# A change to a kernel

A Trainium2 kernel in raw Bass. Each change is traced through the code before it is run; then its result is given, and at the end why.

## The inputs

From the reference program:

~~~python
D_MODEL = 1024
BATCH = 1
SEQ = 1024
DEPTH = 2
DEC_BATCH = 8
DEC_SEQ = 1
PAST_LEN = 4096
PAGE_SIZE = 128
MIX_W = D_MODEL
MLA_V = 128
MLA_W = D_MODEL // 2
MLA_HEADS = MLA_W // MLA_V
MLA_NOPE = 128
MLA_ROPE = 64
MLA_QK = MLA_NOPE + MLA_ROPE
Q_LORA = (3 * D_MODEL) // 8
KV_LORA = D_MODEL // 4
ROPE_THETA = 10000.0
ATTN_SCALE = MLA_QK ** -0.5
Q_BLOCK = 128
RWKV_W = D_MODEL // 4
RWKV_HEAD = 64
RWKV_HEADS = RWKV_W // RWKV_HEAD
DECAY_LORA = 64
ICLR_LORA = 64
SHIFT_W = 3 * RWKV_W + DECAY_LORA + ICLR_LORA
GN_EPS = 64e-5
GM_W = D_MODEL // 4
GM_GROUPS = 4
GM_GROUP_W = GM_W // GM_GROUPS
CHUNK = 128
IN_SPLITS = (Q_LORA, KV_LORA, MLA_ROPE, MLA_W, SHIFT_W, RWKV_W, GM_W, GM_W, GM_W)
IN_W = Q_LORA + KV_LORA + MLA_ROPE + MLA_W + SHIFT_W + RWKV_W + 3 * GM_W
RMS_EPS = 1e-6
kernel_name = "hybrid_mla_rwkv7_gmlp_step"
F32 = jnp.float32
~~~

The reference program's inputs, by name, type and shape:

~~~text
x_prompt: float32 [1, 1024, 1024]
x_sample: float32 [8, 1, 1024]
c_prompt: float32 [1, 1024]
c_sample: float32 [8, 1024]
cache_ckv: float32 [2, 320, 128, 256]
cache_kpe: float32 [2, 320, 128, 64]
page_table: int32 [8, 32]
state_wkv: float32 [2, 8, 4, 64, 64]
state_shift: float32 [2, 8, 896]
w_ada: float32 [2, 1024, 3072]
b_ada: float32 [2, 3072]
norm_pre_g: float32 [2, 1024]
norm_post_g: float32 [2, 1024]
w_in: float32 [2, 1024, 3136]
q_norm_g: float32 [2, 384]
kv_norm_g: float32 [2, 256]
w_uq: float32 [2, 384, 4, 192]
w_uk: float32 [2, 256, 4, 128]
w_uv: float32 [2, 256, 4, 128]
rw_mu: float32 [2, 896]
rw_w0: float32 [2, 256]
rw_w_decay_up: float32 [2, 64, 256]
rw_a0: float32 [2, 256]
rw_w_a_up: float32 [2, 64, 256]
rw_k_k: float32 [2, 256]
rw_k_a: float32 [2, 256]
rw_r_k: float32 [2, 4, 64]
rw_lnx_g: float32 [2, 256]
rw_lnx_b: float32 [2, 256]
gm_ln_g: float32 [2, 256]
gm_ln_b: float32 [2, 256]
gm_w_s: float32 [2, 4, 128, 128]
gm_b_s: float32 [2, 4, 128]
w_out: float32 [2, 1024, 1024]
~~~

## The kernel

This version passes the check below. Parts that the changes do not touch are left out, as marked.

~~~python
import itertools
from contextlib import ExitStack
import numpy as np
import concourse.bass as bass
from concourse import mybir
F32 = mybir.dt.float32
I32 = mybir.dt.int32
ALU = mybir.AluOpType
ACT = mybir.ActivationFunctionType
AX = mybir.AxisListType
P = 128
D = 1024
KT = D // P
S = 1024
# ... lines 15 to 18 left out
H = 4
# ... lines 20 to 23 left out
SCALE = float(192) ** -0.5
# ... lines 25 to 33 left out
LEVELS = 5
HC = 64
NCH = S // HC
NCONST = C_ROPE + 9 * 96
BLOCKS = ([(f"q{i}", i * 128, 128) for i in range(3)]
          + [(f"g{i}", 704 + i * 128, 128) for i in range(4)]
          + [(f"gv{i}", 2624 + i * 128, 128) for i in (1, 0)]
          + [(f"rw{i}", 1216 + i * 128, 128) for i in range(7)]
# ... lines 42 to 45 left out
def constants():
# ... lines 47 to 57 left out
    for n in range(LEVELS):
# ... lines 59 to 78 left out
def bass_hybrid_trunk(nc, a):
    with ExitStack() as ctx:
# ... lines 81 to 83 left out
        def sem(name):
            s = ctx.enter_context(nc.semaphore(name))
            sems.append(s)
            return s
# ... lines 88 to 90 left out
        RB = sb("RB", [P, 25792])
# ... lines 92 to 94 left out
        CST = sb("CST", [P, NCONST])
# ... lines 96 to 108 left out
        qps = sb("qps", [P, NS, H])
        olat = sb("olat", [P, 2, H, NS])
        knt = sb("knt", [P, 3, NS])
        ecol = sb("ecol", [P, 2, NCH])
# ... lines 113 to 143 left out
        with nc.Block() as block:
            @block.sync
            def _(sp):
# ... lines 147 to 151 left out
            def _(dve):
# ... lines 153 to 155 left out
            def _(act):
# ... lines 157 to 159 left out
        with nc.Fori(0, DEPTH) as layer:
# ... lines 161 to 186 left out
            with nc.Block() as block:
                @block.sync
                def _(sp):
# ... lines 190 to 198 left out
                def _(pe):
# ... lines 200 to 230 left out
                def _(pool):
# ... lines 232 to 234 left out
                def _(dve):
# ... lines 236 to 251 left out
                    for r in range(2):
                        m = (4, 2)[r]
                        dve.tensor_tensor(modT[:, 16 * r:16 * r + 4 * m, :].rearrange("p (c j) x -> p c j x", j=4),
                                          PB[:, 6 * r, :].rearrange("p (j c x) -> p c j x", j=4, c=4)[:, 0:m, :, 0:9],
                                          vec[:, 16 * r:16 * r + 4 * m].rearrange("p (c j) -> p c j", j=4).unsqueeze(3).broadcast_to([P, m, 4, 9]), ALU.add)
                    dve.drain()
                    dve.scalar_tensor_tensor(sc1[:], modT[:, 8:16, :], 1.0,
                                             vec[:, V_PRE:V_PRE + 8].unsqueeze(2).broadcast_to([P, 8, 9]),
# ... lines 260 to 269 left out
                def _(act):
# ... lines 271 to 339 left out
            sv_io = sem("sv_io")
# ... lines 341 to 344 left out
            def load(sp, q):
                regs = [sp.alloc_register(f"page{q}_{j}") for j in range(8)]
# ... lines 347 to 367 left out
            qdup = R0[0:NS, 7 * T:7 * T + 512].rearrange("p (h w c) -> p h w c", h=H, w=2)
# ... lines 369 to 375 left out
            blkno = {n: i for i, (n, _, _) in enumerate(BLOCKS)}
# ... lines 377 to 381 left out
            JOBS = [(f"g{i}", c) for i in range(4) for c in range(3)] + [("gv", t) for t in range(9)] \
                + [("rw0", 0), ("gvs", 0), ("rw0", 1), ("rw0", 2)] + [(f"rw{i}", c) for i in range(1, 7) for c in range(3)] \
# ... lines 384 to 387 left out
            NI = NT * H
# ... lines 389 to 399 left out
            cmid, cend, e0 = (sm2[:, o:o + 2 * NCH].rearrange("p (f i) -> p f i", f=2) for o in (64, 96, 128))
# ... lines 401 to 412 left out
            plan = []
            halves = [(j, hf) for j in range(len(JOBS)) for hf in range(2)]
            halves[-3], halves[-2] = halves[-2], halves[-3]
            def feed(n):
                for _ in range(n):
                    j, hf = halves.pop(0)
                    plan.append(("F", j, hf))
                    if hf:
                        plan.append(("E", j, 0))
            def units(w):
                plan.extend(("U", w, 3 * f + c) for f in range(2) for c in range(3))
            feed(18)
            plan += [("S", 0, 0), ("MX", 0, 0), ("MX", 1, 0)]
            feed(6)
            plan += [("EX", 0, 0), ("EX", 1, 0), ("NO", 0, 0), ("NO", 1, 0)]
            left = len(halves) - 36
            for u in range(NU):
                share = [left * (4 * u + i + 1) // (4 * NU) - left * (4 * u + i) // (4 * NU) for i in range(4)]
                m = 2 * u + 2
                if m < NI:
                    plan += [("S", u + 1, 0), ("MX", m, 0), ("MX", m + 1, 0)]
                for e in range(2):
                    feed(share[e])
                    order = [("EX", m + e, 0), ("T", 2 * u + e, 0)]
                    plan += [x for x in (order if u + 1 < NSM else order[::-1]) if x[0] == "T" or m < NI]
                    if m < NI:
                        plan.append(("NO", m + e, 0))
                feed(share[2])
                plan.append(("PV", u, 0))
                if 10 <= u < 13:
                    plan.append(("VN", u - 10, 0))
                feed(share[3])
            plan += [("mix", 6, 0), ("mix", 2, 0), ("mix", 3, 0), ("kg", 0, 0), ("kg", 1, 0)]
            feed(6)
            plan += [("tanh", 0, 0), ("sq", 0, 0), ("sq", 1, 0)]
            feed(2)
            units("w")
            plan += [("mix", 0, 0), ("mix", 1, 0)]
            feed(2)
            units("ss")
            plan += [("ld", 0, 0)]
            feed(2)
            units("a")
            plan += [("ex", 0, 0), ("ex", 0, 1), ("ld", 1, 0)]
            feed(2)
            plan += [("ex", 1, 0), ("ex", 1, 1), ("mix", 4, 0), ("mix", 5, 0), ("kr", 0, 0), ("kr", 1, 0)]
            feed(2)
            plan += [("uk", f, c) for f in range(2) for c in range(3)]
            feed(8)
            plan += [("rh", 0, 0), ("rh", 1, 0)]
            units("bo")
            plan += [("silu", 0, 0), ("silu", 1, 0), ("fac", 0, 0), ("fac", 1, 0)]
            feed(4)
            for t in range(NT):
                feed(1)
                plan.append(("z", t, 0))
                if t == 3:
                    plan.append(("sv", 0, 0))
                if t == 6:
                    plan.append(("turn", 0, 0))
            plan.append(("zs", 0, 0))
            assert not halves
            with nc.Block() as block:
                @block.sync
                def _(sp):
                    for i in range(len(BLOCKS)):
# ... lines 479 to 494 left out
                        if i == 2:
# ... lines 496 to 502 left out
                            sp.dma_start(kvg, a["kv_norm_g"][lay].broadcast_to([P, KVL])).then_inc(s_w, 16)
                            sp.dma_start(lng, a["gm_ln_g"][lay].broadcast_to([P, 256])).then_inc(s_w, 16)
                            sp.dma_start(lnb[:], a["gm_ln_b"][lay].broadcast_to([P, 256])).then_inc(s_w, 16)
                            for f in range(2):
                                for g in range(2):
                                    sp.dma_start(bsB[g * 64:(g + 1) * 64, f, :],
                                                 a["gm_b_s"][lay, 2 * f + g].broadcast_to([64, P])).then_inc(s_w, 16)
# ... lines 510 to 526 left out
                    sp.dma_start(a["scr"][0:4].rearrange("v b c -> b v c"), svlo.rearrange("b (v c) -> b v c", v=4)).then_inc(sv_io, 16)
                    sp.dma_start(a["scr"][4:6].rearrange("v b c -> b v c"), svhi.rearrange("b (v c) -> b v c", v=2)).then_inc(sv_io, 16)
# ... lines 529 to 533 left out
                def _(pe):
# ... lines 535 to 622 left out
                    for h in range(H):
# ... lines 624 to 631 left out
                    for r in range(2):
                        for h in range(H):
# ... lines 634 to 637 left out
                    for h in range(H):
                        mm = pe.transpose(smlbank("qps", 0)[:, h * 8:h * 8 + 8], qdup[:, h].rearrange("p w c -> p (w c)"), ident[0:NS, 0:NS])
                    mm.then_inc(sm_full, 1)
                    def query_columns():
# ... lines 642 to 644 left out
                        B = smlbank("q4", 0)
                        for q in range(4):
                            for c in range(4):
                                pe.matmul(B[32 * c:32 * c + 32, q * 64:(q + 1) * 64], ident[:, 32 * q:32 * q + 32], qa,
                                          start=True, stop=True, skip_group_check=True)
                        for w in range(2):
                            pe.matmul(B[0:32, 320:328], qabs[:, w, :], knt[:, w, :], start=(w == 0), stop=False, skip_group_check=True)
                        pe.matmul(B[0:32, 320:328], qk, knt[0:64, 2, :], start=False, stop=True, skip_group_check=True)
                        for w in range(2):
                            for c in range(4):
                                mm = pe.matmul(B[32 * c:32 * c + 32, 256 + 32 * w:288 + 32 * w], ident[0:64, 32 * w:32 * w + 32], qk,
# ... lines 656 to 782 left out
                    for what, n, x in plan:
# ... lines 784 to 800 left out
                def _(act):
# ... lines 802 to 814 left out
                    for h in range(H):
                        full(f"qn{h}")
                        act.activation(qT[:, h, :].rearrange("p (c t) -> p c t", c=3), bigbank(f"qn{h}"), ACT.Identity).then_inc(big_free, 1)
                    for h in range(H):
# ... lines 819 to 821 left out
                    def leave(j):
# ... lines 823 to 829 left out
                        if n[:2] == "rw":
# ... lines 831 to 871 left out
                    def chunk_factors(f, part):
# ... lines 873 to 879 left out
                        act.activation(ecol[:, f, :], cend[:, f, :], ACT.Exp, scale=-KAPPA)
                        act.drain()
                    for what, n, x in plan:
# ... lines 883 to 906 left out
                def _(pool):
# ... lines 908 to 936 left out
                    for o, j in enumerate(MIX):
                        if o >= 2:
                            pool.wait_ge(mx_done, o - 1)
                        pool.tensor_tensor(DT[:, o % 2, 0:S], pT[:, j, 0:S], pT[:, j, 1:S + 1], ALU.subtract)
                        pool.tensor_tensor(DT[:, o % 2, S:T], shs[:, j, :], pT[:, j, S + 1:T + 1], ALU.subtract).then_inc(df_done, 1)
# ... lines 942 to 954 left out
                def _(dve):
# ... lines 956 to 976 left out
                    dve.tensor_tensor(wsT[:], wsT[:], CST[:, C_IU:C_IU + P].unsqueeze(1).broadcast_to([P, 4, P]), ALU.mult).then_inc(ws_done, 1)
                    def rotate(t):
# ... lines 979 to 982 left out
                        x = smlbank("qp", t)[0:n, 0:256].rearrange("p (h w c) -> p h w c", h=H, w=2)
                        A = qtmp[0:n, t % 2, 0].rearrange("p (h w c) -> p h w c", h=H, w=2)
                        B = qtmp[0:n, t % 2, 1].rearrange("p (h w c) -> p h w c", h=H, w=2)
                        r = rope[0:n, t, :]
                        for w in range(2):
                            dve.tensor_tensor(A[:, :, w], x[:, :, w], r[:, 0:32].unsqueeze(1).broadcast_to([n, H, 32]), ALU.mult)
                        dve.tensor_tensor(B[:, :, 0], x[:, :, 1], r[:, 32:64].unsqueeze(1).broadcast_to([n, H, 32]), ALU.mult)
                        dve.tensor_tensor(B[:, :, 1], x[:, :, 0], r[:, 64:96].unsqueeze(1).broadcast_to([n, H, 32]), ALU.mult).then_inc(sm_free, 1)
                        dve.drain()
                        dve.tensor_tensor(qtmp[0:n, t % 2, 0], qtmp[0:n, t % 2, 0], qtmp[0:n, t % 2, 1], ALU.add).then_inc(qr_done, 1)
                        if t == 8:
                            dve.drain()
                            for w in range(2):
                                dve.tensor_copy(qdup[:, :, w], qtmp[0:n, 0, 0].rearrange("p (h c) -> p h c", h=H))
# ... lines 997 to 1016 left out
                    dve.tensor_scalar(scq, rq[:, 0:8], SCALE, None, ALU.mult)
                    dve.tensor_scalar(nscq, rq[:, 0:8], -SCALE, None, ALU.mult)
# ... lines 1019 to 1026 left out
                    dve.tensor_tensor(qT[:, :, S:T], qT[:, :, S:T], rqs.unsqueeze(1).broadcast_to([P, H, NS]), ALU.mult).then_inc(qs_done, 1)
                    full("qabs", 0)
                    dve.tensor_copy(qabs[:].rearrange("p r (b h) -> p r h b", h=H),
                                    smlbank("qabs", 0)[:, 0:64].rearrange("p (r h b) -> p r h b", r=2, h=H)).then_inc(sm_free, 1)
                    full("qps", 0)
                    dve.tensor_tensor(qps[:].rearrange("p b h -> p h b"), smlbank("qps", 0)[:, 0:32].rearrange("p (h b) -> p h b", h=H),
                                      rqs.unsqueeze(1).broadcast_to([P, H, NS]), ALU.mult).then_inc(sm_free, 1)
                    for t in range(8):
                        if t == 2:
                            full("q4", 0)
                            B = smlbank("q4", 0)
                            dve.tensor_copy(Q4[:, 0:8].rearrange("p (r q) m -> p q r m", r=2), B[:, 0:256].rearrange("p (q r m) -> p q r m", q=4, r=2))
                            dve.tensor_copy(Q4[:, 8:10], B[:, 256:320].rearrange("p (w m) -> p w m", w=2))
                            dve.tensor_tensor(knx, B[0:32, 320:328], m8[0:32], ALU.mult).then_inc(sm_free, 1)
                            dve.drain()
                            dve.tensor_reduce(kn, knx, AX.X, ALU.add)
# ... lines 1043 to 1063 left out
                    def rows_normal(g):
                        dve.wait_ge(pw_done, 3)
                        for t in range(3 * g, 3 * g + 3):
                            last = dve.tensor_scalar(vraw[:, t, :], vraw[:, t, :], mv[:, t, 0:1], rv[:, t:t + 1], ALU.subtract, ALU.mult)
                        if g == 2:
                            last.then_inc(vn_dve, 1)
                    def maxima(n):
# ... lines 1071 to 1076 left out
                        dve.tensor_reduce(mxr[:, n:n + 1], src, AX.X, ALU.max)
# ... lines 1078 to 1126 left out
                    def factored(f):
# ... lines 1128 to 1133 left out
                        dve.tensor_tensor(kk3[:, :, 0:1], kk3[:, :, 0:1], e0[:, f, :].unsqueeze(2), ALU.mult)
                    def log_decay(f):
                        x = X[:, f, 0:S].rearrange("p (i t) -> p i t", t=HC)
                        dve.wait_ge(rr_done, 3 + 3 * f)
                        for i in range(NCH):
                            dve.tensor_tensor_scan(x[:, i, :], ones[:, 0:HC], x[:, i, :], 0.0, ALU.mult, ALU.add)
                        dve.drain()
                        dve.tensor_copy(cmid[:, f, :].unsqueeze(2), x[:, :, HC // 2 - 1:HC // 2])
                        dve.drain()
                        dve.tensor_tensor(cend[:, f, :].unsqueeze(2), x[:, :, HC - 1:HC], cmid[:, f, :].unsqueeze(2), ALU.subtract)
                        dve.drain()
                        dve.tensor_tensor(cend[:, f, 0:NCH - 1], cend[:, f, 0:NCH - 1], cmid[:, f, 1:NCH], ALU.add)
                        dve.tensor_tensor(x, x, cmid[:, f, :].unsqueeze(2).broadcast_to([P, NCH, HC]), ALU.subtract).then_inc(cm_done, 1)
# ... lines 1147 to 1160 left out
                    for what, n, x in plan:
                        if what == "E":
                            leave(n)
                        elif what == "MX":
                            maxima(n)
                        elif what == "NO":
                            normalise(n)
                        elif what == "VN":
                            rows_normal(n)
                        elif what == "PV":
                            gated(n)
                        elif what == "mix":
                            mix(n)
                        elif what == "kg":
                            key_gain(n)
                        elif what == "ld":
                            log_decay(n)
                        elif what == "kr":
                            key_rate(n)
                        elif what == "uk":
                            unit_key(n, x)
                        elif what == "U" and n == "bo":
                            bonus(x // 3, x % 3)
                        elif what == "rh":
                            received(n)
                        elif what == "fac":
                            factored(n)
                        elif what == "z":
                            mixing(n)
                        elif what == "zs":
                            sample_rows()
                        elif what == "turn":
                            dve.wait_ge(pg_in[0], 128)
                            dve.wait_ge(pg_in[1], 128)
                            pages = RB[:, HB[0]:HB[0] + 2 * QW].rearrange("p (s c) -> p s c", c=KW)
                            dve.transpose(WUQ[:, 0:1024].rearrange("p (n j c) -> p j n c", n=2, j=16),
                                          pages[:, :, RP:RP + 64].rearrange("p j (n c) -> p j n c", n=2)).then_inc(kt_done, 1)
            s_gs = sem("s_gs")
            s_kn = sem("s_kn")
            pg_free = sem("pg_free")
            kt_used = sem("kt_used")
            nm_done = sem("nm_done")
            xe_done = sem("xe_done")
            pp_full = sem("pp_full")
            pp_done = sem("pp_done")
            ol_full = sem("ol_full")
            cb_full = sem("cb_full")
            cb_done = sem("cb_done")
            cb_exp = sem("cb_exp")
            os_ready = sem("os_ready")
            os_full = sem("os_full")
# ... lines 1212 to 1217 stand in the diff
            x_done = sem("x_done")
            y_full = sem("y_full")
            ty_done = sem("ty_done")
            ak_full = sem("ak_full")
            ak_done = sem("ak_done")
            ta_full = sem("ta_full")
            ta_done = sem("ta_done")
            tb_full = sem("tb_full")
            tb_done = sem("tb_done")
            z_full = sem("z_full")
            z_done = sem("z_done")
            uu_full = sem("uu_full")
            uu_done = sem("uu_done")
            hh_full = sem("hh_full")
            st_done = sem("st_done")
            oo_full = sem("oo_full")
            oo_done = sem("oo_done")
            so_done = sem("so_done")
            po_done = sem("po_done")
            blk = lambda x, r, c: x.rearrange("p (d r c) -> p d r c", d=4, r=r, c=c)
            AK = [blk(R1[:, o:o + 512], 2, HC) for o in (0, 512)]
            TOK = [R1[:, o:o + 768].rearrange("p (v d c) -> p v d c", v=3, d=4) for o in (1024, 1792)]
            AbT = [R1[:, o:o + 256].rearrange("p (d c) -> p d c", d=4) for o in (2560, 2816)]
            Tt = [R1[:, o:o + 256].rearrange("p (d c) -> p d c", d=4) for o in (3072, 3328)]
            S0 = R1[:, 3584:4096].rearrange("p (i f v) -> p i f v", i=4, f=2)
            Bm = RB[:, 15448:16088].rearrange("p (n d c) -> p n d c", n=LEVELS, d=4)
            Tm, Tc, XX, Lo = (RB[:, o:o + P].rearrange("p (d c) -> p d c", d=4) for o in (16088, 16216, 16344, 16472))
            Zs, Sg = (RB[:, o:o + P].rearrange("p (f v) -> p f v", f=2) for o in (16600, 16728))
            Bc = RB[:, 19456:19584].rearrange("p (d c) -> p d c", d=4)
            PT = RB[:, 16856:17368].rearrange("p (s m) -> p s m", s=4)
            ssv, stm = (RB[:, o:o + 1024].rearrange("p (v k) -> p v k", k=64) for o in (17368, 18392))
            i32, i64, mk, e0c, e1c, n8 = (CST[:, o:o + w] for o, w in (
                (C_I32, 32), (C_I64, 64), (C_MK, 128), (C_E0, 1), (C_E1, 1), (C_N8, NS)))
            lev = CST[:, C_LEV:C_LEV + LEVELS * 32].rearrange("p (n c) -> p n c", n=LEVELS)
            t6 = 6 * (T + 1)
            svk = R4[:, t6:t6 + 320].rearrange("p (j k) -> p j k", k=64)
            svv, sva, svo = (R4[:, t6 + o:t6 + o + 16] for o in (320, 336, 352))
            gsum = wsT[:, 0, :]
            knB = bsB[0:32].rearrange("p f c -> p (f c)")
            KTr = WUQ[:, 0:2048].rearrange("p (n j c) -> p n j c", n=4, j=16)
            osb = WUQ[:, 0:256]
            nU = WUQ[:, 2048:2304].rearrange("p (c f v) -> p c f v", c=2, f=2)
            mx16, L16, mxm = (sm2[:, o:o + 16] for o in (0, 16, 32))
            Lo2, mxo, fw, gl2, w2 = (sm2[:, o:o + 2] for o in (48, 50, 52, 54, 56))
            m1, nM, gl, rw, nmb = (sm2[:, o:o + 1] for o in (58, 59, 60, 61, 62))
            eo, we = (sm2[0:32, o:o + 1] for o in (64, 65))
            mxa, mxb = sm2[:, 74:75], sm2[:, 75:76]
            gm1, g128 = wsT[0:1, 2, 0:32], wsT[0:1, 1, :]
            sc_ = lambda h: PB[:, 2 * (h % 2):2 * (h % 2) + 2, 0:256]
# ... lines 1267 to 1270 left out
            STEPS = ["MA", "Z0", "X1", "U0", "Y1", "H0", "X2", "Z1", "Y2", "U1", "X3", "H1", "Y3", "OO",
                     "X4", "AK", "Y4", "TA", "X5", "Y5", "TB"]
            chain = ("Z", "U", "H", "O")
            plan = []
            for h in range(NH):
                mine = [("rw", n) for n in (STEPS[0:11] if h % 2 == 0 else STEPS[11:])]
                for rb in range(0, NB, 2):
                    plan += [(h, "S", rb), (h, "S", rb + 1)]
                    if rb == 2 and h:
                        plan.append((h - 1, "PT", 0))
                    if rb == 4 and h:
                        plan.append((h - 1, "PV", 0))
                    if rb < 8:
                        plan += [(h // 2, *mine.pop(0)), (h // 2, *mine.pop(0))]
                rest = [(h // 2, *x) for x in mine]
                plan += rest[:1] + [(h, "MX", 0)] + rest[1:] + [(h, "EX", 0)]
            plan += [(NH - 1, "PT", 0), (NS, "rw", "Z0"), (NH - 1, "PV", 0), (0, "FC", 1), (NS, "rw", "U0"), (0, "FC", 2), (NS, "rw", "H0"),
                     (0, "FC", 3), (NS, "rw", "Z1"), (0, "FC", 4), (NS, "rw", "U1"), (0, "FC", 5), (NS, "rw", "H1"), (0, "FC", 6),
                     (NS, "rw", "OO")]
            with nc.Block() as block:
                @block.sync
                def _(sp):
                    load(sp, 3)
                    sp.dma_start(gsum, a["gsum"]).then_inc(s_gs, 16)
                    sp.wait_ge(sv_io, 32)
                    for q in range(4):
                        sp.dma_start(svk[bass.ds(q, 32, step=4)], a["scr"][0:5].rearrange("v b (h k) -> (b h) v k", k=64)).then_inc(sv_io, 16)
                    sp.dma_start(svv, a["scr"][5].rearrange("b (m c) -> (b m) c", c=16)).then_inc(sv_io, 16)
                    sp.dma_start(ssv.rearrange("p v k -> p (v k)"), dram("state_wkv")).then_inc(sv_io, 16)
                    for q in range(4, 2 * NH):
# ... lines 1301 to 1303 left out
                        if q == 5:
                            for b in range(NS):
                                sp.dma_start(knB[4 * b:4 * b + 4], a["ckv"][lay, S + b:S + b + 1].rearrange("l p c -> (l p) c").broadcast_to([4, KVL])).then_inc(s_kn, 16)
                    sp.wait_ge(so_done, 1)
                    sp.dma_start(dram("wkv_s"), ssv.rearrange("p v k -> p (v k)")).then_inc(sv_io, 16)
                    sp.wait_ge(so_done, 2)
                    sp.dma_start(a["scr"][0].rearrange("b (m c) -> (b m) c", c=16), svo).then_inc(sv_io, 16)
                    sp.wait_ge(st_done, NCH + 1)
                    sp.dma_start(dram("wkv_p"), S0[:, NCH % 4]).then_inc(sv_io, 16)
                    sp.wait_ge(sv_io, 16 * 11)
                @block.tensor
                def _(pe):
                    qp = [slice(32 * q, 32 * q + 32) for q in range(4)]
                    heads = [(d, d // 2, d % 2, w) for d in range(4) for w in range(2)]
                    def prepare(p, n):
                        B = PB[:, 5, :].rearrange("p (v d c) -> p v d c", v=2, d=4)
                        B32 = PB[:, 5, 0:P].rearrange("p (d c) -> p d c", d=4)
                        B6 = PB[:, 6, :].rearrange("p (d r c) -> p d r c", d=4, r=2)
                        at = lambda c, lo=0, w=HC: slice(p * P + c * HC + lo, p * P + c * HC + lo + w)
                        at1 = lambda c: slice(p * P + c * HC + 1, p * P + c * HC + HC + 1)
                        if n == "MA":
                            if p >= 1:
                                pe.wait_ge(ty_done, p)
                            for d, c, f, w in heads:
                                mm = pe.matmul(B[hp[w], :, d, :], A2[hp[w], f, at(c)], A13[hp[w], bass.ds(0, 2, step=2), f, at(c)],
# ... lines 1329 to 1349 left out
                        elif n == "X5":
                            pe.wait_ge(tm_done, LEVELS * p + LEVELS)
# ... lines 1352 to 1357 left out
                        elif n == "Y5":
                            pe.wait_ge(x_done, LEVELS * p + LEVELS)
# ... lines 1360 to 1366 left out
                        elif n[0] == "X":
                            lv = int(n[1])
                            pe.wait_ge(tm_done, LEVELS * p + lv)
                            if lv == 1:
                                pe.wait_ge(lo_done, p + 1)
                            elif lv == 2:
                                pe.wait_ge(bm_done, p + 1)
                            for d in range(4):
                                for q in range(4):
                                    mm = pe.matmul(B32[qp[q], d, :], Bm[qp[q], lv, d, :], Tm[qp[q], d, :],
                                                   start=True, stop=True, skip_group_check=True, tile_position=(32 * q, 32 * q))
                            mm.then_inc(x_full, 1)
                        elif n[0] == "Y":
                            pe.wait_ge(x_done, LEVELS * p + int(n[1]))
# ... lines 1381 to 1385 left out
                    def follow(p, n):
                        B = PB[:, 6, 0:P].rearrange("p (f v) -> p f v", f=2)
# ... lines 1388 to 1392 left out
                        if n[0] == "Z":
                            pe.wait_ge(ta_done, p + 1)
                            pe.wait_ge(tb_done, p + 1)
                            pe.wait_ge(st_done, i + 1)
                            for f in range(2):
                                for w in range(2):
                                    pe.matmul(B[hp[w], f, :], AK[k][hp[w], 2 * c + f, 0, :], vt[hp[w], 2 * c + f, :],
                                              start=True, stop=False, skip_group_check=True)
                                for w in range(2):
                                    mm = pe.matmul(B[hp[w], f, :], A1[hp[w], f, i * HC:(i + 1) * HC], S0[hp[w], i % 4, f, :],
                                                   start=False, stop=True, skip_group_check=True)
                            mm.then_inc(z_full, 1)
                        elif n[0] == "U":
                            pe.wait_ge(ty_done, p + 1)
                            pe.wait_ge(z_done, i + 1)
                            for f in range(2):
                                for w in range(2):
                                    mm = pe.matmul(B[hp[w], f, :], Tt[k][hp[w], 2 * c + f, :], Zs[hp[w], f, :],
                                                   start=True, stop=True, skip_group_check=True)
                            mm.then_inc(uu_full, 1)
                        elif n[0] == "H":
                            pe.wait_ge(uu_done, i + 1)
                            for d, f in ((2 * c, 0), (2 * c + 1, 1)):
                                for w in range(2):
                                    pe.matmul(B[hp[w], f, :], kt[hp[w], d, :], vt[hp[w], d, :], start=True, stop=False, skip_group_check=True)
                                for w in range(2):
                                    mm = pe.matmul(B[hp[w], f, :], bt[hp[w], d, :], nU[hp[w], c, f, :], start=False, stop=True, skip_group_check=True)
                            mm.then_inc(hh_full, 1)
                        elif n == "OO":
                            pe.wait_ge(st_done, 2 * p + 3)
                            for c, f in ((0, 0), (0, 1), (1, 0), (1, 1)):
# ... lines 1424 to 1428 left out
                                for w in range(2):
                                    mm = pe.matmul(BO[hp[w], f, c, :], S0[hp[w], i % 4, f, :], A3[hp[w], f, i * HC:(i + 1) * HC],
                                                   start=False, stop=True, skip_group_check=True)
                            mm.then_inc(oo_full, 1)
                    for h, what, g in plan:
                        if what == "rw" and g[0] in chain:
                            if h >= 1:
                                follow(h - 1, g)
                        elif what == "rw":
# ... lines 1438 to 1492 left out
                def _(act):
                    def prepare(p, n):
                        k = p % 2
                        B = PB[:, 5, :].rearrange("p (v d c) -> p v d c", v=2, d=4)
                        B32 = PB[:, 5, 0:P].rearrange("p (d c) -> p d c", d=4)
                        if n == "MA":
                            act.wait_ge(ma_full, p + 1)
                            act.wait_ge(ab_done, p + 1)
                            for w in range(2):
                                op = act.activation(Lo[64 * w:64 * w + 32], B[64 * w:64 * w + 32, 0, :, 32:64], ACT.Identity, scale=-1.0)
# ... lines 1503 to 1517 left out
                        elif n == "Y5":
                            act.wait_ge(y_full, LEVELS * p + LEVELS)
                            act.activation(Tt[k][:, :, 32:64], B32, ACT.Identity)
                            act.activation(Tt[k][:, :, 0:32], Tc, ACT.Identity, scale=e0c).then_inc(ty_done, 1)
                        elif n[0] == "X":
                            act.wait_ge(x_full, LEVELS * p + int(n[1]))
                            act.activation(XX, B32, ACT.Identity).then_inc(x_done, 1)
                    def follow(p, n):
                        if n[0] == "Z":
                            i = 2 * p + int(n[1])
                            act.wait_ge(z_full, i + 1)
                            act.activation(Zs, PB[:, 6, 0:P].rearrange("p (f v) -> p f v", f=2), ACT.Identity).then_inc(z_done, 1)
                        elif n[0] == "U":
                            c = int(n[1])
                            act.wait_ge(uu_full, 2 * p + c + 1)
                            act.activation(nU[:, c], PB[:, 6, 0:P].rearrange("p (f v) -> p f v", f=2), ACT.Identity, scale=-1.0).then_inc(uu_done, 1)
                        elif n == "OO":
                            act.wait_ge(oo_full, p + 1)
                            act.activation(A3[:, :, p * P:(p + 1) * P], PB[:, 6, 0:2 * P].rearrange("p (f t) -> p f t", f=2), ACT.Identity).then_inc(oo_done, 1)
                    for h, what, g in plan:
                        if what == "rw" and g[0] in chain:
                            if h >= 1:
                                follow(h - 1, g)
                        elif what == "rw":
                            prepare(h, g)
                        elif what == "EX":
                            act.wait_ge(nm_done, h + 1)
                            if h:
                                act.wait_ge(pp_full, h)
                            act.activation(prb.rearrange("p (s q c) -> p q s c", s=8, q=2), sc_(h).rearrange("p q (s c) -> p q s c", s=8),
                                           ACT.Exp, bias=nmb, scale=SCALE, accum_out=L16[:, h:h + 1]).then_inc(xe_done, 1)
                        elif what == "PT":
                            act.wait_ge(pp_full, h + 1)
                            if h:
                                act.wait_ge(pg_free, 2 * h)
                            t4 = PB[:, 4, :].rearrange("p (s w m) -> p s w m", s=4, w=2)
                            for w in range(2):
                                for e in range(2):
                                    op = act.activation(PT[hp[w], :, e * 64:(e + 1) * 64], t4[hp[e], :, w, :], ACT.Identity)
                            op.then_inc(pp_done, 1)
                        elif what == "FC" and g == 3:
                            act.wait_ge(cb_done, 3)
                            act.activation(fw, mxo, ACT.Exp, bias=nM, scale=SCALE)
                            act.activation(eo, kn, ACT.Exp, bias=nM[0:32], scale=SCALE).then_inc(cb_exp, 1)
                @block.gpsimd
                def _(pool):
                    steps = itertools.count(1)
                    def then_next(op):
                        op.then_inc(po_done, 1)
                        pool.wait_ge(po_done, next(steps))
                    def rowsum(to):
                        w = 32
# ... lines 1570 to 1590 stand in the diff
                        h, rb = i // 5, 2 * (i % 5)
                        if i >= 2:
                            dve.wait_ge(kt_used, i - 1)
                        if rb == 0:
                            for q in (2 * h, 2 * h + 1):
                                dve.wait_ge(pg_in[q % QS], 128 * (q // QS + 1))
                        pages = RB[:, HB[h % 3]:HB[h % 3] + 2 * QW].rearrange("p (s c) -> p s c", c=KW)
                        o = 2 * (i % 2)
                        dve.transpose(KTr[:, o:o + 2].rearrange("p n j c -> p j n c"),
                                      pages[:, :, fcol(rb):fcol(rb) + 64].rearrange("p j (n c) -> p j n c", n=2)).then_inc(kt_done, 1)
# ... lines 1601 to 1609 stand in the diff
                        if n == "MA":
# ... lines 1611 to 1625 stand in the diff
                                              mk.rearrange("p (r c) -> p r c", r=2).unsqueeze(1).broadcast_to([P, 4, 2, HC]), ALU.mult).then_inc(ak_done, 1)
                        elif n[0] == "Y" and n != "Y5":
                            dve.wait_ge(y_full, LEVELS * p + int(n[1]))
                            dve.tensor_tensor(Tm, Tm, PB[:, 5, 0:P].rearrange("p (d c) -> p d c", d=4), ALU.add)
                            dve.drain()
                            dve.transpose(Tc.rearrange("p d c -> p (d c)"), Tm.rearrange("p d c -> p (d c)")).then_inc(tm_done, 1)
                    def follow(p, n):
                        B = PB[:, 6, 0:P].rearrange("p (f v) -> p f v", f=2)
# ... lines 1634 to 1645 stand in the diff
                                follow(h - 1, g)
                        elif what == "rw":
                            prepare(h, g)
                        elif what == "S":
                            if g % 2 == 0 and 5 * h + g // 2 + 1 < 5 * NH:
                                turn(5 * h + g // 2 + 1)
                        elif what == "MX":
                            dve.wait_ge(kt_used, 5 * (h + 1))
                            dve.tensor_reduce(mxa, sc_(h), AX.XY, ALU.max)
                            dve.drain()
                            dve.tensor_copy(mxb[0:64], mxa[64:128])
                            dve.tensor_copy(mxb[64:128], mxa[0:64])
                            dve.drain()
                            dve.tensor_tensor(mx16[:, h:h + 1], mxa, mxb, ALU.max)
                            dve.drain()
                            dve.tensor_scalar(nmb, mx16[:, h:h + 1], -SCALE, n8[:, h // 2:h // 2 + 1], ALU.mult, ALU.add).then_inc(nm_done, 1)
                        elif what == "FC" and g == 1:
                            dve.wait_ge(xe_done, NH)
                            dve.tensor_tensor(mxm.rearrange("p (b f) -> p b f", f=2), mx16.rearrange("p (b f) -> p b f", f=2),
                                              m8.unsqueeze(2).broadcast_to([P, NS, 2]), ALU.mult)
                            dve.tensor_reduce(Lo2, L16.rearrange("p (b f) -> p f b", f=2), AX.X, ALU.add)
                            dve.drain()
                            dve.tensor_reduce(mxo, mxm.rearrange("p (b f) -> p f b", f=2), AX.X, ALU.add)
                            dve.drain()
                            dve.tensor_tensor(m1, mxo[:, 0:1], mxo[:, 1:2], ALU.max)
                            dve.drain()
                            dve.tensor_tensor(m1[0:32], m1[0:32], kn, ALU.max).then_inc(cb_done, 1)
                        elif what == "FC" and g == 2:
                            dve.wait_ge(cb_full, 1)
                            dve.tensor_reduce(gm1, PB[0:1, 4, 0:P].rearrange("p (c m) -> p m c", c=4), AX.X, ALU.max)
                            dve.drain()
                            dve.tensor_copy(g128.rearrange("p (c m) -> p c m", c=4), gm1.unsqueeze(1).broadcast_to([1, 4, 32])).then_inc(cb_done, 1)
                        elif what == "FC" and g == 3:
                            dve.wait_ge(cb_full, 2)
                            dve.tensor_scalar(nM, PB[:, 4, 256:257], -SCALE, None, ALU.mult).then_inc(cb_done, 1)
                        elif what == "FC" and g == 4:
                            dve.wait_ge(cb_exp, 1)
                            dve.tensor_tensor(gl2, Lo2, fw, ALU.mult)
                            dve.drain()
                            dve.tensor_reduce(gl, gl2, AX.X, ALU.add)
                            dve.drain()
                            dve.tensor_tensor(gl[0:32], gl[0:32], eo, ALU.add).then_inc(cb_done, 1)
                        elif what == "FC" and g == 5:
                            dve.wait_ge(cb_full, 3)
                            dve.reciprocal(rw, PB[:, 4, 258:259])
                            dve.drain()
                            dve.tensor_scalar(w2, fw, rw, None, ALU.mult)
                            dve.tensor_tensor(we, eo, rw[0:32], ALU.mult)
                            dve.drain()
                            dve.wait_ge(ol_full, 1)
                            dve.wait_ge(s_kn, 16 * NS)
                            dve.tensor_scalar(osb, PB[:, 7, 0:KVL], w2[:, 0:1], None, ALU.mult)
                            dve.drain()
                            dve.scalar_tensor_tensor(osb, PB[:, 7, KVL:2 * KVL], w2[:, 1:2], osb, ALU.mult, ALU.add)
                            dve.drain()
                            dve.scalar_tensor_tensor(osb[0:32], knB, we, osb[0:32], ALU.mult, ALU.add).then_inc(os_ready, 1)
                        elif what == "FC" and g == 6:
                            dve.wait_ge(os_full, 1)
                            dve.tensor_copy(olat[:].rearrange("p r h b -> p r b h"), PB[:, 4, 0:64].rearrange("p (r b h) -> p r b h", r=2, h=H))
            s_uv = sem("s_uv")
            s_or = sem("s_or")
            s_wo = ada_in[0:4]
            wo_in = [16 * len(range(i, KT, NADA)) + 16 for i in range(4)]
            s_x = sem("s_x")
            s_y = sem("s_y")
            gp_ready = sem("gp_ready")
            dg_full = sem("dg_full")
            dg_done = sem("dg_done")
            om_full = sem("om_full")
# ... lines 1715 to 1747 left out
            with nc.Block() as block:
                @block.sync
                def _(sp):
# ... lines 1751 to 1761 left out
                def _(pe):
# ... lines 1763 to 1796 left out
                    for h in range(H):
# ... lines 1798 to 1831 left out
                def _(act):
# ... lines 1833 to 1868 left out
                def _(pool):
# ... lines 1870 to 1874 left out
                def _(dve):
# ... lines 1876 to 1908 left out
                    dve.tensor_tensor(gp, modT[:, 16:24, :], vec[:, V_POST:V_POST + 8].unsqueeze(2).broadcast_to([P, 8, 9]), ALU.mult)
# ... lines 1910 to 1917 left out
                    dve.tensor_tensor(mixT[:, 0:4, S:T], mixT[:, 0:4, S:T], PB[:, 6, 0:H * NS].rearrange("p (h c) -> p h c", h=H), ALU.mult)
# ... lines 1919 to 1947 left out
def layout(i):
# ... lines 1949 to 1957 left out
    return {
# ... lines 1959 to 1967 left out
        "w_in": np.stack([win[..., c:c + w] for _, c, w in BLOCKS], axis=2),
# ... lines 1969 to 1978 left out
def results(r):
    x, ckv, kpe = r["x_stream"], r["ckv"], r["kpe"]
    wkv = r["wkv_p"].reshape(DEPTH, 2, 64, 2, 64).transpose(0, 3, 1, 4, 2).reshape(DEPTH, 1, H, 64, 64)
    sh = r["shift"].transpose(0, 3, 2, 1).reshape(DEPTH, NS + 1, 896)
    return (x[-1, :S][None], x[-1, S:][:, None], ckv[:, None, :S], kpe[:, None, :S], ckv[:, S:, None], kpe[:, S:, None],
            wkv, r["wkv_s"].reshape(DEPTH, NS, H, 64, 64), sh[:, 0:1], sh[:, 1:], r["vchunk_p"][:, None], r["vchunk_s"][:, :, None])
def kernel(**inputs):
    import concourse.bacc as bacc
    from concourse.bass_utils import run_bass_kernel_spmd
# ... lines 1988 to 1998 left out
~~~

## The check

Each version is built for the chip and then run in the instruction-level simulator with its race detector on. The run must end, and the outputs must be finite and agree with the reference within bounds. A version can fail by a data race, a semaphore race, a deadlock, NaN or inf, wrong values, a read of memory that it has not written, or a refusal by the build. The simulator fills memory that was never written with NaN and refuses most reads of bytes that still belong to an earlier tile. The race detector takes semaphore waits and drains, with what follows from them, as order. Queue order serves between TensorE's matmuls and transposes, except in the row-tile case below; on another engine it does not order a compute instruction's write after an earlier compute instruction's read, whatever the distance. It also counts as data races, when nothing orders them, two engines on one PSUM bank and 32-partition quadrant, reads included; two matmuls from different row tiles of one tiling mode into one bank and quadrant; and two Pool instructions in which different Q7 cores both read or both write the same 16 partitions, the cores being counted from each operand's start partition. A wait on an engine's compute instruction covers its earlier compute instructions. Most reads of SBUF or PSUM bytes last written under another tensor's name are refused, padding included.

## Change 1, to the kernel above

~~~diff
--- before.py
+++ after.py
@@ -1212,6 +1212,8 @@
             ma_full = sem("ma_full")
             tm_done = sem("tm_done")
             bm_done = sem("bm_done")
+            bc_done = sem("bc_done")
+            sg_done = sem("sg_done")
             ab_done = sem("ab_done")
             lo_done = sem("lo_done")
             x_full = sem("x_full")
@@ -1570,21 +1572,47 @@
                         while w > 1:
                             then_next(pool.tensor_tensor(stm[:, :, 0:w], stm[:, :, 0:w], stm[:, :, w:2 * w], ALU.add))
                             w //= 2
+                            yield
                         then_next(pool.tensor_tensor(to.unsqueeze(2), stm[:, :, 0:1], stm[:, :, 1:2], ALU.add))
-                    r_, k_, kk_, b_, d_ = (svk[:, j, :].unsqueeze(1).broadcast_to([P, 16, 64]) for j in range(5))
-                    vb, sab = (x.unsqueeze(2).broadcast_to([P, 16, 64]) for x in (svv, sva))
-                    pool.wait_ge(sv_io, 16 * 8)
-                    then_next(pool.tensor_tensor(stm, ssv, kk_, ALU.mult))
-                    rowsum(sva)
-                    then_next(pool.tensor_tensor(ssv, ssv, d_, ALU.mult))
-                    then_next(pool.tensor_tensor(stm, sab, b_, ALU.mult))
-                    then_next(pool.tensor_tensor(ssv, ssv, stm, ALU.subtract))
-                    then_next(pool.tensor_tensor(stm, vb, k_, ALU.mult))
-                    then_next(pool.tensor_tensor(ssv, ssv, stm, ALU.add))
-                    pool.sem_inc(so_done, 1)
-                    then_next(pool.tensor_tensor(stm, ssv, r_, ALU.mult))
-                    rowsum(svo)
-                    pool.sem_inc(so_done, 1)
+                        yield
+                    def sample_steps():
+                        r_, k_, kk_, b_, d_ = (svk[:, j, :].unsqueeze(1).broadcast_to([P, 16, 64]) for j in range(5))
+                        vb, sab = (x.unsqueeze(2).broadcast_to([P, 16, 64]) for x in (svv, sva))
+                        pool.wait_ge(sv_io, 16 * 8)
+                        then_next(pool.tensor_tensor(stm, ssv, kk_, ALU.mult))
+                        yield
+                        yield from rowsum(sva)
+                        then_next(pool.tensor_tensor(ssv, ssv, d_, ALU.mult))
+                        yield
+                        then_next(pool.tensor_tensor(stm, sab, b_, ALU.mult))
+                        yield
+                        then_next(pool.tensor_tensor(ssv, ssv, stm, ALU.subtract))
+                        yield
+                        then_next(pool.tensor_tensor(stm, vb, k_, ALU.mult))
+                        yield
+                        then_next(pool.tensor_tensor(ssv, ssv, stm, ALU.add))
+                        pool.sem_inc(so_done, 1)
+                        yield
+                        then_next(pool.tensor_tensor(stm, ssv, r_, ALU.mult))
+                        yield
+                        yield from rowsum(svo)
+                        pool.sem_inc(so_done, 1)
+                    sample = sample_steps()
+                    for h, what, g in plan:
+                        if what == "rw" and g[0] == "H":
+                            i = 2 * (h - 1) + int(g[1])
+                            if 0 <= i < NCH - 1:
+                                pool.wait_ge(st_done, i + 2)
+                                pool.tensor_tensor(Sg, S0[:, (i + 1) % 4], ecol[:, :, i + 1:i + 2].broadcast_to([P, 2, 64]), ALU.mult).then_inc(sg_done, 1)
+                            if g == "H1":
+                                for _ in range(3):
+                                    next(sample, None)
+                        elif what == "rw" and g == "MA":
+                            pool.wait_ge(bc_done, h + 1)
+                            pool.tensor_tensor(Bm[:, 2:], Bc.unsqueeze(1).broadcast_to([P, LEVELS - 2, 4, 32]),
+                                               lev[:, 2:].unsqueeze(2).broadcast_to([P, LEVELS - 2, 4, 32]), ALU.mult).then_inc(bm_done, 1)
+                    for _ in sample:
+                        pass
                 @block.vector
                 def _(dve):
                     def turn(i):
@@ -1601,9 +1629,6 @@
                     dve.memset(S0[:, 0], 0.0)
                     dve.memset(Sg, 0.0)
                     dve.drain().then_inc(st_done, 1)
-                    def levels(lo, hi):
-                        return dve.tensor_tensor(Bm[:, lo:hi], Bc.unsqueeze(1).broadcast_to([P, hi - lo, 4, 32]),
-                                                 lev[:, lo:hi].unsqueeze(2).broadcast_to([P, hi - lo, 4, 32]), ALU.mult)
                     def prepare(p, n):
                         k = p % 2
                         B = PB[:, 5, :].rearrange("p (v d c) -> p v d c", v=2, d=4)
@@ -1611,15 +1636,15 @@
                             dve.wait_ge(ma_full, p + 1)
                             dve.tensor_scalar(Bc, B[:, 0, :, 0:32], e0c, None, ALU.mult)
                             dve.drain()
-                            dve.scalar_tensor_tensor(Bc, B[:, 0, :, 32:64], e1c, Bc, ALU.mult, ALU.add)
+                            dve.scalar_tensor_tensor(Bc, B[:, 0, :, 32:64], e1c, Bc, ALU.mult, ALU.add).then_inc(bc_done, 1)
                             dve.tensor_tensor(AbT[k], B[:, 1], mk[:, HC:].unsqueeze(1).broadcast_to([P, 4, HC]), ALU.mult).then_inc(ab_done, 1)
                             dve.drain()
-                            levels(0, 2)
+                            dve.tensor_tensor(Bm[:, 0:2], Bc.unsqueeze(1).broadcast_to([P, 2, 4, 32]),
+                                              lev[:, 0:2].unsqueeze(2).broadcast_to([P, 2, 4, 32]), ALU.mult)
                             dve.drain()
                             dve.tensor_tensor(Tc, Bm[:, 0], i32.unsqueeze(1).broadcast_to([P, 4, 32]), ALU.add)
                             dve.drain()
                             dve.transpose(Tm.rearrange("p d c -> p (d c)"), Tc.rearrange("p d c -> p (d c)")).then_inc(tm_done, 1)
-                            levels(2, LEVELS).then_inc(bm_done, 1)
                         elif n == "AK":
                             dve.wait_ge(ak_full, p + 1)
                             dve.tensor_tensor(AK[k], PB[:, 6, :].rearrange("p (d r c) -> p d r c", d=4, r=2),
@@ -1634,12 +1659,11 @@
                         if n[0] == "H":
                             i = 2 * p + int(n[1])
                             dve.wait_ge(hh_full, i + 1)
+                            if i >= 1:
+                                dve.wait_ge(sg_done, i)
                             for f in range(2):
                                 op = dve.scalar_tensor_tensor(S0[:, (i + 1) % 4, f, :], B[:, f, :], ecol[:, f, i:i + 1], Sg[:, f, :], ALU.mult, ALU.add)
                             op.then_inc(st_done, 1)
-                            if i + 1 < NCH:
-                                dve.drain()
-                                dve.tensor_tensor(Sg, S0[:, (i + 1) % 4], ecol[:, :, i + 1:i + 2].broadcast_to([P, 2, 64]), ALU.mult)
                     for h, what, g in plan:
                         if what == "rw" and g[0] in chain:
                             if h >= 1:
~~~

### Trace

1. Hunks in order.
   - Semaphores `bc_done` and `sg_done` are added through `sem(...)`.
   - The Pool block: `rowsum` becomes a generator, and the sample recurrence over `ssv`, `stm`, `sva`, `svo` becomes `sample_steps()`. A walk over `plan` adds Pool writes of `Sg` and `Bm[:, 2:]`.
   - DVE: `levels` goes.
   - DVE `MA`: the second write of `Bc` gains an increment of `bc_done`, `Bm[:, 0:2]` is written inline, and the write of `Bm[:, 2:]` goes.
   - DVE `H`: a wait on `sg_done` is added; a drain and the `Sg` product go.

2. Plan indices. `turn` runs five times a head, so NB is 10. An even head pops `STEPS[0:11]`, eight in the loop and three in `rest`; an odd head pops the other ten. `MA` therefore appears for h = 0..7, and `H0`, `H1` for h = 0..7 and again as `(NS, "rw", ...)` with NS = 8. Pool uses `i = 2 * (h - 1) + int(g[1])`: -2 and -1 at h = 0, skipped by `0 <= i`; then 0..15, with 15 skipped because NCH = 1024/64 = 16. So `sg_done` reaches 15.

3. Do the `Sg` counts meet? `dve.drain().then_inc(st_done, 1)` makes `st_done` 1; H of i makes it i+2.
   - i = 0: DVE reads the memset `Sg` with no wait, after its own drain, and sets 2. Pool waits `i + 2` = 2, writes `Sg` from `S0[:, 1]` and `ecol` column 1, `sg_done` = 1.
   - i = 1: DVE waits `sg_done` 1.
   - i = 7: Pool's step 6 gave 7, which DVE waits for; `st_done` = 9 and Pool waits 9.
   - i = 15: DVE waits 15, given by Pool's step 14.
   The values and the factor index match the removed product.

4. Can Pool overwrite `Sg` while DVE still reads it? The increment of `st_done` sits on the f = 1 instruction, and a wait on it covers f = 0. The next read follows `dve.wait_ge(sg_done, i)`. Pool's read of `S0[:, (i + 1) % 4]` must end before H of i+4 rewrites the slot; that H waits for `sg_done` i+4, and Pool's step i gave i+1. Ordered both ways.

5. Is Pool's read of `Bc` closed on both sides? The write side is `scalar_tensor_tensor(Bc, ...).then_inc(bc_done, 1)`; Pool waits `h + 1`, and the preceding `tensor_scalar` is drained. On the other side, `MA` of p+1 overwrites `Bc` after `dve.wait_ge(ma_full, p + 2)` in that trip's terms. PE issues those MA matmuls after X2 of p, whose branch has `pe.wait_ge(bm_done, p + 1)`. Pool's completion thus reaches DVE through PE, although DVE has no wait on `bm_done`. DVE's own read of `Bc` for `Bm[:, 0:2]` is followed by drains.

6. Can Pool write `Bm[:, 2:]` while PE reads the previous pair's levels? At p = 1, `bc_done` 2 follows `ma_full` 2. MA of pair 1 is behind X2, X3, X4 of pair 0 on TensorE, where the Trainium skill's tensor engine page says matmuls start and complete in program order. Pair 0's reads are over. X1 reads `Bm[:, 1]`, which DVE still writes, before the transpose that raises `tm_done`. X2 waits for Pool; X3 and X4 sit behind that wait. DVE's columns 0:2 and Pool's 2:5 are disjoint. The printed lines show no other reader of levels 2 to 4; lines 1352 to 1357 are left out.

7. Which hazards did the removed DVE drain and last write guard? In H the drain stood only between `S0` and the product on the same engine. Taking the neighbours: `Tm` in Y1 is written after `y_full`, which follows PE's `tm_done` wait. `Tc` written in MA follows Y4's transpose by way of X5's `tm_done` wait and `ma_full`, and ACT's read of `Tc` by way of `ty_done`, which PE waits for before MA. The `MX` buffers have drains of their own; `turn` waits `kt_used`. No pair leaned on the removed drain.

8. PSUM. `Bm`, `Bc`, `Sg`, `S0`, `ecol` are all SBUF, so Pool touches no bank. DVE's reads of bank 5 in MA keep `ab_done` before ACT's `Lo`; the reads of bank 6 in H are still announced by the same `st_done` increment, only later.

9. Does the sample generator lose or reorder a step? `rowsum` runs w = 32, 16, 8, 4, 2 and then the final add: 6 yields. The total is 1 + 6 + 5 + 1 + 6 = 19 yields, and a 20th `next` does the last `sem_inc`. `H1` comes 9 times with three calls, 27 available, so the seventh H1 ends it and the closing loop is empty. Each `then_next` waits for `po_done` at its own count; the interleaved Pool operations do not touch `po_done`. Those operations use bytes other than `stm` (RB 18392 to 19416): `Bc` starts at 19456, `Sg` ends at 16856, and `Bm` lies below 16088.

10. Could longer use of `ssv`, `stm`, `svk` collide with another engine? Pool had no ordering with PE, ACT or DVE in this block except `so_done`, which in the printed lines only SP waits for. SP still stores `ssv` and `svo` after it. Some lines of the other engines are left out.

11. Deadlock. Pool's first sample step waits `sv_io` 128: two stores, four `svk`, `svv`, `ssv`, eight DMAs, all issued before SP's loop over q = 4 and up. The body of `load(sp, 3)` is left out, but the old Pool stream needed it too, and pair 0's `Bm` is already issued before Pool stalls there. Otherwise every new wait names an increment by an item at or before it in the same `plan`: Pool MA on DVE MA, DVE H of i on Pool H of i-1, PE X2 on Pool MA. SP's late wait on `so_done` follows its loads, so PE is not starved of pages by it. No cycle.

12. Are the Pool operands legal? `Bm[:, 2:]` is [128, 3, 4, 32], with `Bc` and `lev` broadcast to the same shape; `Sg` is [128, 2, 64]. All are fp32 and start at partition 0, so core k keeps its own 16 partitions in every Pool instruction. Step-0 broadcasts already occur in `kk_`. The DVE form of the same patterns has three free dimensions; the skill does not give Pool a smaller limit.

13. Semaphore hygiene: `bc_done` has only DVE increments, `sg_done` only Pool's, each at exact counts. Both enter `sems`; the clearing lines and the semaphore total are left out.

14. Weighing. No fault was found. The riskiest new access is Pool's read of `Bc` against DVE's overwrite in the next MA, closed by `pe.wait_ge(bm_done, p + 1)` ahead of the matmuls that raise `ma_full`. The version is expected to pass; the residue lies in lines left out.

Verdict before the run: it passes the check (chance of passing: 89 in 100).

### Result

The version passed the check. It also gave the right result on a Trainium2 chip.

## Why change 1 passed

A near version failed with a data race:

~~~text
RaceCondition: Serialization hazard (Pool instruction with Q7 core 4 reading SBUF partitions 64-79 then Pool instruction with Q7 core 0 reading SBUF partitions 64-79): the earlier instruction is Pool instruction #69 and engine Pool is only synchronized with Pool instructions through #68 when the current instruction issues; two Q7 cores both reading, or both writing, the same 16 SBUF partitions at the same time can corrupt data and hang the Pool engine (seen on trn2 hardware). Make the Pool engine wait for the earlier instruction's completion before it issues the current one.
Earlier instruction:
[cut]
~~~

From that version to this one (the hunks that bear on the fault; one other is left out):

~~~diff
--- before.py
+++ after.py
@@ -1606,17 +1605,11 @@
                                 pool.wait_ge(st_done, i + 2)
                                 pool.tensor_tensor(Sg, S0[:, (i + 1) % 4], ecol[:, :, i + 1:i + 2].broadcast_to([P, 2, 64]), ALU.mult).then_inc(sg_done, 1)
+                            if g == "H1":
+                                for _ in range(3):
+                                    next(sample, None)
                         elif what == "rw" and g == "MA":
                             pool.wait_ge(bc_done, h + 1)
                             pool.tensor_tensor(Bm[:, 2:], Bc.unsqueeze(1).broadcast_to([P, LEVELS - 2, 4, 32]),
                                                lev[:, 2:].unsqueeze(2).broadcast_to([P, LEVELS - 2, 4, 32]), ALU.mult).then_inc(bm_done, 1)
-                        elif what == "MX":
-                            pool.wait_ge(mr_done, h + 1)
-                            pool.tensor_copy(mxb[0:64], mxa[64:128])
-                            then_next(pool.tensor_copy(mxb[64:128], mxa[0:64]))
-                            then_next(pool.tensor_scalar(mx16[:, h:h + 1], mxa, mxb, None, ALU.max))
-                            pool.tensor_scalar(nmb, mx16[:, h:h + 1], -SCALE, n8[:, h // 2:h // 2 + 1], ALU.mult, ALU.add).then_inc(nm_done, 1)
-                            if h % 2 == 0:
-                                for _ in range(3):
-                                    next(sample, None)
                     for _ in sample:
                         pass
@@ -1683,7 +1676,12 @@
                         elif what == "MX":
                             dve.wait_ge(kt_used, 5 * (h + 1))
-                            if h:
-                                dve.wait_ge(nm_done, h)
-                            dve.tensor_reduce(mxa, sc_(h), AX.XY, ALU.max).then_inc(mr_done, 1)
+                            dve.tensor_reduce(mxa, sc_(h), AX.XY, ALU.max)
+                            dve.drain()
+                            dve.tensor_copy(mxb[0:64], mxa[64:128])
+                            dve.tensor_copy(mxb[64:128], mxa[0:64])
+                            dve.drain()
+                            dve.tensor_tensor(mx16[:, h:h + 1], mxa, mxb, ALU.max)
+                            dve.drain()
+                            dve.tensor_scalar(nmb, mx16[:, h:h + 1], -SCALE, n8[:, h // 2:h // 2 + 1], ALU.mult, ALU.add).then_inc(nm_done, 1)
                         elif what == "FC" and g == 1:
                             dve.wait_ge(xe_done, NH)
~~~

It could most easily have broken among Pool's own instructions. Pool now runs the `Sg` product, the `Bm[:, 2:]` product and the sample steps in one stream, and neither `sg_done` nor `bm_done` is waited for by Pool. Where no other wait orders two of them, their operands keep them safe: neither writes bytes that the other uses, and every Pool operand of the new walk and of `sample_steps()` starts at partition 0 and spans all 128, so core k uses the same 16 partitions in each.

The near version put the `mxb` copies, the maximum into `mx16` and the `nmb` scaling on Pool too. `pool.tensor_copy(mxb[0:64], mxa[64:128])` reads from start partition 64, so core 0 reads 64-79, which core 4 reads in a full-width instruction. The message reports that pair, with Pool synchronised only through #68. Instruction #69 is not named; it is likely the `Sg` product of an `H0` or `H1`, whose `sg_done` DVE first waits for at the next `H`, so `mr_done` need not cover it. In this version the two half-width copies are DVE's.

The deciding rule is the check's: cores count from the operand's start partition. Across engines, `sg_done`, `st_done`, `bc_done` and the PE wait on `bm_done` order `Sg`, `S0`, `Bc` and `Bm`.

The trace in hindsight. The forecast was right. Step 12 decided it: all Pool operands "start at partition 0, so core k keeps its own 16 partitions", the property the near version broke; steps 3 to 6 closed the cross-engine order. The recounts hold: 15 `sg_done` increments, 19 yields against 27 calls, and eight DMAs for `sv_io` 128. Steps 6, 10, 11 and 13 leaned partly on left-out lines (other readers of `Bm`, `load`, the clearing and total of semaphores); the passing run leaves no fault there in the simulator. Step 12's doubt about three free dimensions on Pool is settled for this shape by the build and the chip result.

To carry over. When work moves onto the Pool queue beside instructions that Pool does not wait for, compare the start partitions of all their operands: an operand starting at 64 puts core 0 on partitions that core 4 serves in a full-width instruction.
